# A change to a kernel

A Trainium2 kernel in raw Bass. Each change is traced through the code before it is run; then its result is given, and at the end why.

## The inputs

From the reference program:

~~~python
D_MODEL = 1024
BATCH = 1
SEQ = 1024
DEPTH = 1
DEC_BATCH = 8
DEC_SEQ = 16
PAST_LEN = 1024
CHUNK = 64
WINDOW = 128
HEAD_DIM = 64
N_HEADS_A = D_MODEL // (2 * HEAD_DIM)
N_KV_A = 2
GQA_GROUP = N_HEADS_A // N_KV_A
N_HEADS_B = D_MODEL // (2 * HEAD_DIM)
DK_B = 64
DV_B = 64
Q_A = N_HEADS_A * HEAD_DIM
KV_A = N_KV_A * HEAD_DIM
W_B = N_HEADS_B * DK_B
V_B = N_HEADS_B * DV_B
IN_WIDTH = Q_A + 2 * KV_A + 2 * W_B + 2 * V_B
SPLITS = (Q_A, Q_A + KV_A, Q_A + 2 * KV_A, Q_A + 2 * KV_A + W_B,
          Q_A + 2 * KV_A + 2 * W_B, Q_A + 2 * KV_A + 2 * W_B + V_B)
MIX_WIDTH = Q_A + V_B
N_EXPERTS = 16
N_GROUPS = 4
EXPERTS_PER_GROUP = N_EXPERTS // N_GROUPS
TOP_K = 2
D_EXPERT = D_MODEL // 2
RMS_EPS = 1e-6
NEG_INF = -1e30
kernel_name = 'hymba_swa_sink_hgrn2_grouped_moe_stream_step'
_drawn_inputs = setup_inputs
def setup_inputs(seed: int = 0) -> dict:
    key = jax.random.key(seed)
    ks = jax.random.split(key, 24)
    f32 = jnp.float32
    R = min(WINDOW, PAST_LEN)
    def nrm(k, shape, scale):
        return jax.random.normal(k, shape, f32) * scale
    return {
        'x_prompt': nrm(ks[0], (BATCH, SEQ, D_MODEL), 1.0),
        'x_sample': nrm(ks[1], (DEC_BATCH, DEC_SEQ, D_MODEL), 1.0),
        'cache_k': nrm(ks[2], (DEPTH, DEC_BATCH, R, N_KV_A, HEAD_DIM), 1.0),
        'cache_v': nrm(ks[3], (DEPTH, DEC_BATCH, R, N_KV_A, HEAD_DIM), 1.0),
        'state_hgrn': nrm(ks[4], (DEPTH, DEC_BATCH, N_HEADS_B, DK_B, DV_B), 0.5),
        'c_prompt': nrm(ks[5], (BATCH, D_MODEL), 1.0),
        'c_sample': nrm(ks[6], (DEC_BATCH, D_MODEL), 1.0),
        'w_ada': nrm(ks[7], (DEPTH, D_MODEL, 6 * D_MODEL), 0.5 * D_MODEL ** -0.5),
        'b_ada': nrm(ks[8], (DEPTH, 6 * D_MODEL), 0.02),
        'ln1': 1.0 + nrm(ks[9], (DEPTH, D_MODEL), 0.02),
        'ln2': 1.0 + nrm(ks[10], (DEPTH, D_MODEL), 0.02),
        'w_in': nrm(ks[11], (DEPTH, D_MODEL, IN_WIDTH), D_MODEL ** -0.5),
        'q_norm': 1.0 + nrm(ks[12], (DEPTH, HEAD_DIM), 0.02),
        'k_norm': 1.0 + nrm(ks[13], (DEPTH, HEAD_DIM), 0.02),
        'sinks': nrm(ks[14], (DEPTH, N_HEADS_A), 1.0),
        'lb_param': nrm(ks[15], (DEPTH, N_HEADS_B * DK_B), 0.5),
        'o_norm': 1.0 + nrm(ks[16], (DEPTH, DV_B), 0.02),
        'w_out': nrm(ks[17], (DEPTH, MIX_WIDTH, D_MODEL), MIX_WIDTH ** -0.5),
        'w_router': nrm(ks[18], (D_MODEL, N_EXPERTS), D_MODEL ** -0.5),
        'router_bias': nrm(ks[19], (N_EXPERTS,), 0.01),
        'w_e_gate': nrm(ks[20], (DEPTH, N_EXPERTS, D_MODEL, D_EXPERT), D_MODEL ** -0.5),
        'w_e_up': nrm(ks[21], (DEPTH, N_EXPERTS, D_MODEL, D_EXPERT), D_MODEL ** -0.5),
        'w_e_down': nrm(ks[22], (DEPTH, N_EXPERTS, D_EXPERT, D_MODEL), D_EXPERT ** -0.5),
    }
def setup_inputs(seed=0):
    import zlib
    import numpy as np
    out = dict(_drawn_inputs(seed))
    spreads = {}
    factors = {'ln1': 2.814,
     'q_norm': 22.847,
     'k_norm': 2.798,
     'sinks': 25.248,
     'o_norm': 5.174,
     'cache_v': 4.403,
     'ln2': 6.901,
     'router_bias': 3.51}
    for name, (base, spread) in spreads.items():
        noise = np.random.default_rng([zlib.crc32(name.encode()), seed]).standard_normal(out[name].shape)
        drawn = base * np.exp(spread * noise) if base else spread * noise
        out[name] = __import__('jax').numpy.asarray(drawn.astype(out[name].dtype))
    for name, factor in factors.items():
        out[name] = (out[name] * factor).astype(out[name].dtype)
    return out
~~~

## The kernel

This version passes the check below. Parts that the changes do not touch are left out, as marked.

~~~python
from contextlib import ExitStack
import concourse.bass as bass
from concourse import mybir
F32 = mybir.dt.float32
F32R = mybir.dt.float32r
I32 = mybir.dt.int32
ALU = mybir.AluOpType
ACT = mybir.ActivationFunctionType
AX_X = mybir.AxisListType.X
P = 128
D = 1024
KC = D // P
TP = 8
NT = TP + 1
NB = 8
L = 16
HD = 64
NKV = 2
G = 4
QW = 512
KW = NKV * HD
IN_W = QW + 2 * KW + 4 * QW
CQ, CK, CV, CQB, CFB, CIB, CGB = 0, 512, 640, 768, 1280, 1792, 2304
WIN = 128
NE = 16
# ... lines 26 to 60 left out
TOK_I, TOK_G, TOK_Q, TOK_K, TOK_V = 0, QW, 2 * QW, 3 * QW, 3 * QW + KW
# ... lines 62 to 65 left out
GROUPS = (("i", CIB, QW), ("f", CFB, QW), ("q", CQB, QW), ("kv", CK, 2 * KW), ("qa", CQ, QW), ("g", CGB, QW))
# ... lines 67 to 79 left out
def stream_layer(nc, x, cond, cache_k, cache_v, state_in, w_ada, b_ada, ln1, ln2, w_in, q_norm, k_norm,
                 sinks, o_norm, w_out, w_router, router_bias, w_gate, w_up, w_down,
                 y, k_prompt, v_prompt, s_prompt, k_sample, v_sample, s_sample):
    d = dict(
        x=x, w_out=w_out, w_router=w_router, w_gate=w_gate, w_up=w_up, w_down=w_down, y=y,
# ... lines 85 to 88 left out
    with top:
        def sb(ctx, name, shape, dt=F32):
            return ctx.enter_context(nc.sbuf_tensor(name, shape, dt))
        def sem(name):
            return top.enter_context(nc.semaphore(name))
        b = dict(
            psum=top.enter_context(nc.psum_tensor("psum", [P, 8, 512], F32)), ident=sb(top, "ident", [P, P]),
# ... lines 96 to 99 left out
        with mid:
# ... lines 101 to 107 left out
            b["w_out"] = sb(mid, "w_out_raw", [P, KC, D])
            b["w_ol"] = nc.alloc_sbuf_tensor_at("w_ol", [P, KC, D], F32R, offset=low_at)
            b.update(
                mix_p=sb(mid, "mix_p", [P, 2, KC, P]), w_oh=sb(mid, "w_oh", [P, KC, D], F32R),
                w_r=sb(mid, "w_r", [P, KC, WR]), feat0=sb(mid, "feat0", [P, 4, QW]), tok0=sb(mid, "tok0", [P, TOK]),
                feat0_loaded=sem("feat0_loaded"), tok0_loaded=sem("tok0_loaded"))
            sampling(nc, b, d, sinks, state_in, s_sample)
# ... lines 115 to 120 left out
def load_expert(sp, b, d, e, par, after_gu=None, after_dn=None):
# ... lines 122 to 130 left out
def slope(h):
    return 2.0 ** (-8.0 * (h + 1) / (NKV * G))
def projection(nc, b, d, x, cache_k, cache_v, cond, w_ada, b_ada, ln1, ln2, w_in, q_norm, k_norm, o_norm, k_prompt, v_prompt, k_sample, v_sample):
    psum, ident, level_mask, s_const = b["psum"], b["ident"], b["level_mask"], b["s_const"]
    feat_d, tok_d, mod_rows_d, out_gate_d = d["feat"], d["tok"], d["mod_rows"], d["out_gate"]
    X0, J0, ADA, TURN = 0, 2, 6, 7
    with ExitStack() as ctx:
        def sb(name, shape, dt=F32):
            return ctx.enter_context(nc.sbuf_tensor("p_" + name, shape, dt))
# ... lines 140 to 145 left out
        w_raw = sb("w_raw", [P, 2, KC, QW])
        w_l = nc.alloc_sbuf_tensor_at("p_w_l", [P, 2, KC, QW], F32R, offset=low_at)
        w_h = sb("w_h", [P, 2, KC, QW], F32R)
# ... lines 149 to 159 left out
        mod_a, mod_b = sb("mod_a", [P, 2, KC, NB]), sb("mod_b", [P, 2, KC, NB])
# ... lines 161 to 163 left out
        z = sb("z", [P, 2, QW])
        tok = sb("tok", [P, TOK_RING, QW])
# ... lines 166 to 205 left out
        def _(sp):
            def load_w(g):
# ... lines 208 to 210 left out
                sp.dma_start(w_raw[:, g % 2, :, 0:n], w_in.rearrange("(k p) n -> p k n", p=P)[:, :, a:a + n]).then_inc(w_loaded[g % 2], 16)
# ... lines 212 to 252 left out
            for n, (g, i) in enumerate(JOBS):
# ... lines 254 to 278 left out
                if name == "g" and i == 2:
                    wait_tok_stored(FIRST_JOB[g])
                    sp.dma_start(tok_s[:, TOK_I:TOK_I + QW], tok_d[tile_cols(TP), TOK_I:TOK_I + QW]).then_inc(b["tok_in"], 16)
# ... lines 282 to 296 left out
                else:
                    a = {"i": TOK_I, "qa": TOK_Q, "g": TOK_G}[name]
                    sp.dma_start(tok_d[tile_cols(i), a:a + QW], src).then_inc(done, 16)
# ... lines 300 to 306 left out
        def _(pool):
            link = Chain(pool, s["mask_made"])
            link(pool.memset(ident[:, :], 0.0))
            pool.affine_select(out=ident[:, :], in_=ident[:, :], compare_op=ALU.not_equal, fill=1.0,
# ... lines 311 to 321 left out
            for n, (g, i) in enumerate(JOBS):
# ... lines 323 to 328 left out
                elif name == "qa":
# ... lines 330 to 332 left out
                    pool.tensor_tensor(out.rearrange("p (g k d) -> p k g d", g=G, d=HD),
                                       z[:, z_slot(n), :].rearrange("p (k g d) -> p k g d", k=NKV, d=HD),
                                       bc(bc(norm_w[:, 0, :], 1, G), 1, NKV), ALU.mult).then_inc(s["tok_ready"], 1)
                elif name == "kv":
                    pool.wait_ge(s["t1_ready"], nth(n, "kv", "qa") + 1)
                    pool.tensor_tensor(out[:, 0:KW].rearrange("p (k d) -> p k d", d=HD),
                                       z[:, z_slot(n), 0:KW].rearrange("p (k d) -> p k d", d=HD),
                                       bc(norm_w[:, 1, :], 1, NKV), ALU.mult).then_inc(s["tok_ready"], 1)
# ... lines 341 to 345 left out
        def _(pe):
# ... lines 347 to 352 left out
            def turn_x(t):
# ... lines 354 to 356 left out
                for k in range(KC):
                    last = pe.transpose(psum[:, X0 + k // 4, (k % 4) * P:(k % 4 + 1) * P], x_in[:, t % 2, k * P:(k + 1) * P], ident[:, :])
# ... lines 359 to 361 left out
            for k in range(KC):
                last = pe.transpose(psum[:, TURN, k * NT:(k + 1) * NT], c_row[:, k * P:(k + 1) * P], ident[0:NT, 0:NT])
# ... lines 364 to 370 left out
            for n in range(4):
                last = pe.transpose(psum[:, TURN, n * P:(n + 1) * P], mod4[:, 0, n * P:(n + 1) * P], ident[:, :])
# ... lines 373 to 406 left out
        def _(act):
# ... lines 408 to 412 left out
            def norm(t):
# ... lines 414 to 421 left out
                a(x_in[:, t % 2, :], x_in[:, t % 2, :], ACT.Copy, scale=rs[:, 0:1]).then_inc(s["x_normed"], 1)
            def keep_h(t):
                act.wait_ge(s["h_made"], t + 1)
                a(h_h[:, :, tile_cols(t)], h_tmp[:, :, :], ACT.Copy).then_inc(s["hh_ready"], 1)
            def split(g, part):
# ... lines 427 to 432 left out
                a(w_h[:, g % 2, ks, 0:width], w_raw[:, g % 2, ks, 0:width], ACT.Copy).then_inc(s["wh_ready"], 1)
# ... lines 434 to 439 left out
            for n, (g, i) in enumerate(JOBS):
# ... lines 441 to 450 left out
                if name in ("i", "q"):
# ... lines 452 to 454 left out
                    w = QW if name == "i" else CW
                    ins = a(out[:, 0:w], bank(n)[:, 0:w], ACT.Copy, scale=1.0 if name == "i" else HD ** -0.5)
# ... lines 457 to 491 left out
        def _(dve):
# ... lines 493 to 503 left out
            def split(g, part):
# ... lines 505 to 507 left out
                w = w_raw[:, g % 2, ks, 0:width]
# ... lines 509 to 517 left out
            for kd, cols in ((0, slice(0, 1)), (1, slice(1, NT))):
                for half in range(2):
                    part = slice(4 * half, 4 * half + 4)
                    sh, sc = turned[:, half, :, cols], turned[:, 2 + half, :, cols]
                    if kd == 0:
                        sh, sc = last_bc(sh, NB), last_bc(sc, NB)
                    dve.tensor_copy(mod_b[:, kd, part, :], sh)
                    link(dve.tensor_scalar(mod_a[:, kd, part, :], sc, 1.0, None, ALU.add))
                dve.tensor_tensor(mod_a[:, kd, :, :], mod_a[:, kd, :, :], bc(ln1_t[:, :], 2, NB), ALU.mult).then_inc(s["mod_ready"], 1)
# ... lines 527 to 606 left out
OUT_A, OUT_B, M0, M1, M2, M3, PJ0, PJ1 = range(8)
# ... lines 608 to 612 left out
def sampling(nc, b, d, sinks, state_in, s_sample):
    psum, ident, mix_s = b["psum"], b["ident"], b["mix_p"][:, 1, :, :]
    KS = WIN + L
    BP = NB // 2
    FIRST_LEVEL = LEVELS.index(L // 2)
    NL = len(LEVELS) - FIRST_LEVEL
    with ExitStack() as ctx:
        def sb(name, shape, dt=F32):
            return ctx.enter_context(nc.sbuf_tensor("s_" + name, shape, dt))
        sems = []
        def sem(name):
            sems.append(nc.alloc_semaphore("s_" + name))
            return sems[-1]
        cache_k_sb, cache_v_sb, feat, tok = early_buffers(b)
        v_new = sb("v_new", [L, NB, KW])
        state = sb("state", [P, 4, NB, HD])
        sink = sb("sink", [P, NKV])
        rows_i = sb("rows_i", [P, 4], I32)
# ... lines 631 to 637 stand in the diff
        i_b, gate, qk_n = tok[:, TOK_I:TOK_G], tok[:, TOK_G:TOK_Q], tok[:, TOK_Q:TOK_V]
        q_t = sb("q_t", [P, NB, G * L])
        k_new_t = sb("k_new_t", [P, P])
        cache_t = sb("cache_t", [P, NB, P])
        score = sb("score", [P, NKV, BP, KS])
        top_s, neg_top, sink_e = (sb(n, [P, NKV, BP]) for n in ("top_s", "neg_top", "sink_e"))
        den, rec = sb("den", [P, NKV, BP]), sb("rec", [P, NKV, BP])
        pc_t = sb("pc_t", [P, 8, P])
        pn_t = cache_t[0:L, :, :]
        o_a = sb("o_a", [P, BP, NKV, HD])
        exp_b, k_d, kd_tok, o_n = (sb(n, [P, QW]) for n in "exp_b k_d kd_tok o_n".split())
        gap = sb("gap", [P, NL, QW])
        k_l = gap
        q_l = sb("q_l", [P, NL, QW // 2])
        pair = sb("pair", [P, 2, 4, P])
        row_of = sb("row_of", [P, NB])
        zeros = sb("zeros", [P, D // 2])
        w_oh, w_raw, w_ol, w_r = b["w_oh"], b["w_out"], b["w_ol"], b["w_r"]
        q_m = sb("q_m", [P, 4, NB * (P + L)])
        i_m = sb("i_m", [P, 8, NB, HD])
        new_state = i_m[:, 0:4, :, :]
        o_sq = kd_tok[:, :].rearrange("p (h d) -> p h d", d=HD)
        o_ss, o_rs = sb("o_ss", [P, 8]), sb("o_rs", [P, 8])
        names = """gate_loaded sink_loaded state_loaded vnew_loaded consts act_chain dve_chain pool_chain
            rows_made cache_turned qk_turned cache_t_ready qt_ready expb_ready kgap_ready kexp_ready qe_ready
            gap_ready gap_exp lv_ready diag_mm pair_clear lv_mm pair_ready score_mm
            top_ready probs_ready pc_turned pt_ready pv_mm oa_ready kd_turned kdt_ready im_ready state_mm
            ob_mm osq_ready oss_ready o_rs ob_ready oa_turned ob_turned state_ready stored
            w_out_loaded operands_in zeros_made wh_ready""".split()
        s = {n: sem(n) for n in names}
        ctx.callback(retire, nc, sems)
        block = ctx.enter_context(nc.Block())
        def f4(ap):
            return ap.rearrange("p (c t) -> p c t", t=P)
        def by_request(ap):
            return ap.rearrange("p (n l) -> p n l", l=L)
        @block.sync
        def _(sp):
# ... lines 676 to 694 stand in the diff
                sp.dma_start(d["h2"][ROWS:TABLE, half], zeros[:, :]).then_inc(s["operands_in"], 16)
                sp.dma_start(d["y"][ROWS:TABLE, half], zeros[:, :]).then_inc(s["operands_in"], 16)
# ... lines 697 to 707 stand in the diff
            link = Chain(pool, s["pool_chain"])
            pool.iota(rows_i[:, 0:1], pattern=[[0, 1]], base=0, channel_multiplier=1).then_inc(s["rows_made"], 1)
            pool.iota(dist[:, :], pattern=[[-1, KS]], base=WIN, channel_multiplier=0,
                      allow_small_or_imprecise_dtypes=True).then_inc(s["rows_made"], 1)
            pool.memset(zeros[:, :], 0.0).then_inc(s["zeros_made"], 1)
            link(pool.memset(row_of[:, :], 1.0))
            link(pool.affine_select(out=row_of[:, :], in_=row_of[:, :], compare_op=ALU.is_ge, fill=0.0, base=0,
                                    pattern=[[-L, NB]], channel_multiplier=1))
            link(pool.affine_select(out=row_of[:, :], in_=row_of[:, :], compare_op=ALU.is_ge, fill=0.0, base=L - 1,
                                    pattern=[[L, NB]], channel_multiplier=-1))
            pool.memset(w_r[:, :, NE:WR], 0.0)
            link(pool.memset(q_m[:, :, :], 0.0))
            pool.wait_ge(b["tok_in"], 2 * 16)
            for h in range(8):
                ins = pool.tensor_tensor(i_m[:, h, :, :], bc(i_b[:, h * HD:(h + 1) * HD], 1, NB),
# ... lines 723 to 730 left out
        def _(pe):
# ... lines 732 to 752 left out
            for n in range(NB):
                last = pe.transpose(psum[:, M0 + n // 4, (n % 4) * P:(n % 4 + 1) * P], cache_k_sb[:, n, :], ident[:, :])
# ... lines 755 to 757 left out
            for c in range(5):
                last = pe.transpose(psum[:, M2 + c // 4, (c % 4) * P:(c % 4 + 1) * P], qk_n[:, c * P:(c + 1) * P], ident[:, :])
            last.then_inc(s["qk_turned"], 1)
            level(1)
            pe.wait_ge(s["cache_t_ready"], 1)
            pe.wait_ge(s["qt_ready"], 1)
            for bp in range(BP):
                for new in range(2):
                    for n in (2 * bp, 2 * bp + 1):
                        for kv in range(NKV):
                            r, par = slice(kv * HD, (kv + 1) * HD), n % 2
                            o = psum[par * HD:(par + 1) * HD, M0 + 2 * kv + bp // 2, (bp % 2) * 256:(bp % 2) * 256 + KS]
                            out, keys = (o[:, WIN:KS], k_new_t[r, n * L:(n + 1) * L]) if new else (o[:, 0:WIN], cache_t[r, n, :])
                            last = pe.matmul(out, q_t[r, n, :], keys, start=True, stop=True)
                            if bp == BP - 1 and new and n % 2:
# ... lines 773 to 778 stand in the diff
                last = pe.transpose(psum[:, M0 + n // 4, (n % 4) * P:(n % 4 + 1) * P], score[:, kv, bp, 0:WIN], ident[:, :])
            for n in range(8):
                kv, bp = n // BP, n % BP
                last = pe.transpose(psum[0:L, M2 + n // 4, (n % 4) * P:(n % 4 + 1) * P], score[:, kv, bp, WIN:KS], ident[:, :])
            last.then_inc(s["pc_turned"], 1)
            pe.wait_ge(s["pt_ready"], 2)
            pe.wait_ge(b["cachev_loaded"], 16)
            pe.wait_ge(s["vnew_loaded"], 16)
            for n in range(8):
                kv, bp = n // BP, n % BP
                v = slice(kv * HD, (kv + 1) * HD)
                for par in range(2):
                    q = slice(par * HD, (par + 1) * HD)
                    pe.matmul(psum[q, OUT_A, n * HD:(n + 1) * HD], pc_t[:, n, q], cache_v_sb[:, 2 * bp + par, v], start=True, stop=False)
                for par in range(2):
# ... lines 794 to 803 stand in the diff
            for h in range(8):
                last = pe.matmul(psum[(h % 2) * HD:(h % 2 + 1) * HD, M0 + h // 2, :], kd_tok[:, h * HD:(h + 1) * HD],
                                 i_m[:, h, :, :].rearrange("p n v -> p (n v)"), start=True, stop=True)
            last.then_inc(s["state_mm"], 1)
            pe.wait_ge(s["oa_ready"], 1)
            pe.wait_ge(s["qe_ready"], 1)
            pe.wait_ge(s["state_loaded"], 2 * NB * 16)
            for h in range(8):
                c = slice((h // 2) * HD, (h // 2 + 1) * HD)
                pe.matmul(psum[:, PJ0 + h % 2, c], pair[:, h % 2, h // 2, :], i_b[:, h * HD:(h + 1) * HD],
                          start=(h < 2), stop=False, skip_group_check=True)
            for n in range(NB):
                for h in range(8):
                    r = slice((h % 2) * HD, (h % 2 + 1) * HD)
                    c = slice((h // 2) * HD, (h // 2 + 1) * HD)
                    last = pe.matmul(psum[:, PJ0 + h % 2, c], q_m[r, h // 2, n * P:(n + 1) * P], state[r, h // 2, n, :],
                                     start=False, stop=(n == NB - 1), skip_group_check=True)
                    if n == NB - 1 and h >= 6:
                        last.then_inc(s["ob_mm"], 1)
            for bp in range(BP):
                last = pe.transpose(psum[:, OUT_A, bp * P:(bp + 1) * P], o_a[:, bp, :, :].rearrange("p k d -> p (k d)"), ident[:, :])
            last.then_inc(s["oa_turned"], 1)
            pe.wait_ge(s["ob_ready"], 1)
            for c in range(4):
                last = pe.transpose(psum[:, OUT_B, c * P:(c + 1) * P], o_n[:, c * P:(c + 1) * P], ident[:, :])
            last.then_inc(s["ob_turned"], 1)
        @block.scalar
        def _(act):
            a = nc.scalar.activation
            def split(ks):
                act.wait_ge(s["w_out_loaded"], 3 * 16)
                for k in ks:
                    a(w_oh[:, k, :], w_raw[:, k, :], ACT.Copy).then_inc(s["wh_ready"], 1)
# ... lines 837 to 840 left out
            act.wait_ge(s["consts"], 1)
            for i in range(NL):
                act.wait_ge(s["gap_ready"], i + 1)
                a(gap[:, i, :], gap[:, i, :], ACT.Exp).then_inc(s["gap_exp"], 1)
            a(exp_b[:, :], cum, ACT.Exp).then_inc(s["expb_ready"], 1)
            act.wait_ge(s["cache_turned"], 1)
            a(cache_t[:, :, :], psum[:, M0:M0 + 2, :].rearrange("p a (n t) -> p (a n) t", t=P), ACT.Copy).then_inc(s["cache_t_ready"], 1)
            act.wait_ge(s["qk_turned"], 1)
            a(q_t[:, :, :].rearrange("p n (g l) -> p g n l", g=G), psum[:, M2, :].rearrange("p (g n l) -> p g n l", g=G, l=L), ACT.Copy)
            a(k_new_t[:, :], psum[:, M3, 0:P], ACT.Copy).then_inc(s["qt_ready"], 1)
            act.wait_ge(s["kgap_ready"], 1)
            a(k_d[:, :], k_d[:, :], ACT.Exp).then_inc(s["kexp_ready"], 1)
            act.wait_ge(s["top_ready"], 2)
            for n in range(8):
                kv, bp = n // BP, n % BP
# ... lines 856 to 867 stand in the diff
            inverse_root(o_ss[:, :], o_rs[:, :], HD, Chain(act, s["o_rs"]))
            act.wait_ge(s["oa_turned"], 1)
            for bp in range(BP):
                a(mix_s[:, 0:G, bp * 2 * L:(bp + 1) * 2 * L].rearrange("p g (a l) -> p a g l", a=2),
                  psum[:, OUT_A, bp * P:(bp + 1) * P].rearrange("p (a g l) -> p a g l", a=2, g=G), ACT.Copy)
            act.wait_ge(s["ob_turned"], 1)
            a(mix_s[:, 4:8, :], f4(psum[:, OUT_B, :]), ACT.Copy)
        @block.vector
        def _(dve):
            link = Chain(dve, s["dve_chain"])
            def split(ks):
                for k in ks:
                    dve.wait_ge(s["wh_ready"], k + 1)
                    dve.tensor_tensor(w_ol[:, k, :], w_raw[:, k, :], w_oh[:, k, :].bitcast(F32), ALU.subtract)
            dve.memset(eps[:, :], EPS).then_inc(s["consts"], 1)
# ... lines 883 to 890 left out
            dve.tensor_tensor(by_request(k_d[:, :]), last_bc(by_request(cum)[:, :, L - 1:L], L),
                              by_request(e_k), ALU.add).then_inc(s["kgap_ready"], 1)
            dve.wait_ge(s["diag_mm"], 2)
            dve.tensor_tensor(pair[:, :, :, :].rearrange("p a h t -> p (a h) t"),
                              psum[:, PJ0:PJ0 + 2, :].rearrange("p a (h t) -> p (a h) t", t=P),
                              bc(ident[:, :], 1, 8), ALU.mult).then_inc(s["pair_clear"], 1)
# ... lines 897 to 903 left out
            def place(i):
                h = LEVELS[FIRST_LEVEL + i]
                dve.wait_ge(s["lv_mm"], 2 * (i + 1))
                for a in range(2):
                    out = pair[:, a, :, :].rearrange("p e (n two h) -> p e n two h", two=2, h=h)[:, :, :, 1, :]
                    m = bc(b["level_mask"][:, FIRST_LEVEL + i, :].rearrange("p (n h) -> p n h", h=h).bitcast(I32), 1, 4)
                    src = psum[:, PJ0 + a, 0:4 * HD].rearrange("p (e n h) -> p e n h", e=4, h=h)
                    ins = dve.copy_predicated(out, m, src)
                ins.then_inc(s["pair_ready"], 1)
            place(0)
            dve.wait_ge(s["rows_made"], 2)
            link(dve.tensor_scalar(rows_i[:, 1:2], rows_i[:, 0:1], L - 1, None, ALU.bitwise_and))
            link(dve.tensor_scalar(rows_i[:, 2:3], rows_i[:, 0:1], 4, G - 1, ALU.logical_shift_right, ALU.bitwise_and))
            link(dve.tensor_scalar(rows_i[:, 2:3], rows_i[:, 2:3], -1, 126, ALU.mult, ALU.add))
            link(dve.tensor_scalar(rows_i[:, 2:3], rows_i[:, 2:3], 23, None, ALU.logical_shift_left))
# ... lines 919 to 931 stand in the diff
                for a in range(2):
                    ins = dve.tensor_tensor(score[:, kv, 2 * a:2 * a + 2, :], src[:, a], bc(penalty[:, kv, :], 1, 2), ALU.add)
            link(ins)
            link(dve.tensor_reduce(top_s[:, :, :].rearrange("p k n -> p (k n)"), score[:, :, :, :].rearrange("p k n j -> p (k n) j"),
                                   AX_X, ALU.max))
            dve.wait_ge(s["sink_loaded"], 8 * 16)
            link(dve.tensor_tensor(top_s[:, :, :], top_s[:, :, :], bc(sink[:, :], 2, BP), ALU.max))
            dve.tensor_scalar(neg_top[:, :, :], top_s[:, :, :], -1.0, None, ALU.mult).then_inc(s["top_ready"], 1)
            dve.tensor_tensor(sink_e[:, :, :], bc(sink[:, :], 2, BP), top_s[:, :, :], ALU.subtract).then_inc(s["top_ready"], 1)
            place(2)
            place(3)
            dve.wait_ge(s["probs_ready"], 1)
            link(dve.tensor_tensor(den[:, :, :], den[:, :, :], sink_e[:, :, :], ALU.add))
            link(dve.reciprocal(rec[:, :, :], den[:, :, :]))
            split(range(KC))
            dve.wait_ge(s["pv_mm"], 1)
            dve.tensor_tensor(o_a[:, :, :, :], psum[:, OUT_A, :].rearrange("p (k n d) -> p n k d", k=NKV, d=HD),
                              bc(rec[:, :, :].rearrange("p k n -> p n k"), 3, HD), ALU.mult).then_inc(s["oa_ready"], 1)
            dve.wait_ge(s["state_mm"], 1)
            dve.wait_ge(s["state_loaded"], 2 * NB * 16)
            last = last_bc(by_request(exp_b[:, :])[:, :, L - 1:L], HD)
            old, new = (ap.rearrange("p c n v -> p (c n) v") for ap in (state[:, :, :, :], new_state))
            link(dve.tensor_tensor(new, old, last, ALU.mult))
            dve.tensor_tensor(new, new, psum[:, M0:M0 + 4, :].rearrange("p c (n v) -> p (c n) v", v=HD), ALU.add).then_inc(s["state_ready"], 1)
            dve.wait_ge(s["osq_ready"], 1)
            dve.tensor_reduce(o_ss[:, :], o_sq[:, :, :], AX_X, ALU.add).then_inc(s["oss_ready"], 1)
            dve.wait_ge(s["o_rs"], 2)
            for a in range(2):
                ins = dve.tensor_tensor(o_n[:, :].rearrange("p (c a d) -> p a c d", a=2, d=HD)[:, a],
                                        psum[:, PJ0 + a, 0:4 * HD].rearrange("p (c d) -> p c d", d=HD),
                                        bc(o_rs[:, 4 * a:4 * a + 4], 2, HD), ALU.mult)
            link(ins)
            dve.wait_ge(s["gate_loaded"], 16)
            dve.tensor_tensor(o_n[:, :], o_n[:, :], gate, ALU.mult).then_inc(s["ob_ready"], 1)
def mixing(nc, b, d, x, sinks, s_prompt, router_bias):
    psum, ident, logit = b["psum"], b["ident"], b["logit"]
    OA, OB, M0, M1, S0, S1, W0, W1 = range(8)
# ... lines 969 to 971 left out
    with ExitStack() as ctx:
        def sb(name, shape, dt=F32):
            return ctx.enter_context(nc.sbuf_tensor("m_" + name, shape, dt))
# ... lines 975 to 980 left out
        feat, tok = (b["feat0"], sb("feat1", [P, 4, QW])), (b["tok0"], sb("tok1", [P, TOK]))
# ... lines 982 to 985 left out
        q_t, k_t = sb("q_t", [P, G, P]), sb("k_t", [P, 2 * P])
        v_sb = sb("v_sb", [P, 2, KW])
        dist = sb("dist", [P, 2, 2 * P])
        sink = sb("sink", [P, NKV * G])
        score = sb("score", [P, G, 2 * P])
        p_t = sb("p_t", [P, 2 * G, P])
        top_s, neg_top, sink_e = (sb(n, [P, G]) for n in ("top_s", "neg_top", "sink_e"))
        den, rec = sb("den", [P, NKV, G]), sb("rec", [P, NKV, G])
        part_t, pick_e = sb("part_t", [P, P]), sb("pick_e", [P, NE])
        exp_b, q_e, k_d, kd_tok = (sb(n, [P, QW]) for n in ("exp_b", "q_e", "k_d", "kd_tok"))
        o_n = sb("o_n", [P, QW])
        o_sq = kd_tok[:, :].rearrange("p (h d) -> p h d", d=HD)
        rec_wide = o_n[:, :].rearrange("p (g k d) -> p g k d", g=G, d=HD)
        gap = sb("gap", [P, GAPS, QW])
        prod, head_cols = sb("prod", [P, QW]), sb("head_cols", [P, 2])
        q_l = sb("q_l", [P, 2, QW // 2])
        pair = sb("pair", [P, 2, 4, P])
        state = sb("state", [P, 4, HD])
        o_ss, o_rs = sb("o_ss", [P, 8]), sb("o_rs", [P, 8])
        names = """sinks_loaded table_loaded act_chain dve_chain dist_made eps_made state_ready qk_turned qt_ready
            kgap_ready kexp_ready expb_ready qe_ready v_moved v_ready gap_ready gap_exp lv_ready diag_mm pair_clear lv_mm pair_ready
            prod_ready score_mm top_ready sinkgap_ready probs_ready probs_turned pt_ready pv_mm rec_ready wide_ready kd_turned kdt_ready state_mm
            ob_mm osq_ready oss_ready o_rs ob_ready rec_turned rec_kept mixa_ready ob_turned mixb_ready stored waits_alone
# ... lines 1009 to 1033 left out
        def _(sp):
            def load_tile(t):
                if t >= 2:
                    sp.wait_ge(s["lv_mm"], 2 * NL * (t - 1))
                    sp.wait_ge(s["qe_ready"], t - 1)
                    sp.wait_ge(s["kexp_ready"], t - 1)
# ... lines 1040 to 1057 left out
            for i in range(3):
                sp.dma_start(table[:, i, 0, :], d["mod_rows"][0, i * D:(i + 1) * D].partition_broadcast(P)).then_inc(s["table_loaded"], 16)
                for n in range(NB):
# ... lines 1061 to 1073 left out
            for h in range(2):
                sp.dma_start(s_prompt.rearrange("(c h) k v -> h k c v", h=2)[h], state[h * HD:(h + 1) * HD, :, :]).then_inc(s["stored"], 16)
# ... lines 1076 to 1078 left out
            sp.wait_ge(s["stored"], 2 * 16)
# ... lines 1080 to 1083 left out
        def _(pool):
            pool.iota(dist[:, 0, :], pattern=[[-1, 2 * P]], base=P, channel_multiplier=1,
# ... lines 1086 to 1096 left out
            def widen(t, half):
# ... lines 1098 to 1101 left out
                by_head = rec[:, half, :].rearrange("p (k i) -> p i k", k=NKV)
                pool.tensor_copy(rec_wide[:, 2 * half:2 * half + 2, :, :], bc(by_head, 3, HD)).then_inc(s["wide_ready"], 1)
            for t in range(TP):
# ... lines 1105 to 1119 left out
                if t >= 1:
                    pool.wait_ge(s["kd_turned"], t)
                pool.tensor_tensor(f4(k_d[:, :]), f4(fts(t, EK)), last_bc(f4(fts(t, CUM))[:, :, P - 1:P], P), ALU.add).then_inc(s["kgap_ready"], 1)
# ... lines 1123 to 1135 left out
        def _(pe):
            def turn4(dst, src, done):
                for c in range(4):
                    last = pe.transpose(psum[:, dst, c * P:(c + 1) * P], src[:, c * P:(c + 1) * P], ident[:, :])
# ... lines 1140 to 1158 left out
            def turn_h2(u):
                pe.wait_ge(s["h2_ready"], u + 1)
                for k in range(KC):
                    last = pe.transpose(psum[:, OA + k // 4, (k % 4) * P:(k % 4 + 1) * P], h2[:, k * P:(k + 1) * P], ident[:, :])
# ... lines 1163 to 1175 left out
            def scores(t, a):
# ... lines 1177 to 1179 left out
                for i in range(2):
                    for kv in range(NKV):
# ... lines 1182 to 1184 left out
            def turn_probs(t, a):
                pe.wait_ge(s["probs_ready"], t * 2 + a + 1)
                for half in range(2):
                    for j in range(4):
                        last = pe.transpose(psum[:, S0 + half, j * P:(j + 1) * P], score[:, j, half * P:(half + 1) * P], ident[:, :])
                last.then_inc(s["probs_turned"], 1)
            def values(t, a):
                pe.wait_ge(s["pt_ready"], t * 2 + a + 1)
                pe.wait_ge(s["v_ready"], t + 1)
                for half in range(2):
                    for kv in range(NKV):
# ... lines 1196 to 1199 left out
            def turn_rec(t):
                pe.wait_ge(s["wide_ready"], 2 * t + 2)
                for g in range(G):
                    last = pe.transpose(psum[:, OB, g * P:(g + 1) * P], rec_wide[:, g, :, :].rearrange("p k d -> p (k d)"), ident[:, :])
# ... lines 1204 to 1218 left out
            def turn_qk(t):
# ... lines 1220 to 1222 left out
                qk = toks(t, TOK_Q, QW + KW)
                for c in range(5):
                    last = pe.transpose(psum[:, S0 + c // 4, (c % 4) * P:(c % 4 + 1) * P], qk[:, c * P:(c + 1) * P], ident[:, :])
# ... lines 1226 to 1235 left out
            for t in range(TP):
# ... lines 1237 to 1264 left out
                pe.wait_ge(s["kexp_ready"], t + 1)
                if t:
                    pe.wait_ge(s["logit_ready"], t)
                turn4(OB, k_d, s["kd_turned"])
# ... lines 1269 to 1271 left out
                pe.wait_ge(s["kdt_ready"], t + 1)
                turn_rec(t)
                pe.wait_ge(s["pair_ready"], (t + 1) * NL)
                i_b = toks(t, TOK_I, QW)
                for h in range(8):
                    c = h // 2
                    last = pe.matmul(psum[(h % 2) * HD:(h % 2 + 1) * HD, M1, c * HD:(c + 1) * HD],
                                     kd_tok[:, h * HD:(h + 1) * HD], i_b[:, h * HD:(h + 1) * HD], start=True, stop=True)
# ... lines 1280 to 1288 left out
                for h in range(8):
                    r = slice((h % 2) * HD, (h % 2 + 1) * HD)
                    c = slice((h // 2) * HD, (h // 2 + 1) * HD)
                    last = pe.matmul(psum[:, OA + h % 2, c], q_e[r, (h // 2) * P:(h // 2 + 1) * P], state[r, h // 2, :],
# ... lines 1293 to 1313 left out
        def _(act):
# ... lines 1315 to 1322 left out
            def copy_probs(t, kv):
                act.wait_ge(s["probs_turned"], t * 2 + kv + 1)
                a(p_t[:, :, :], psum[:, S0:S0 + 2, :].rearrange("p a (n t) -> p (a n) t", t=P), ACT.Copy).then_inc(s["pt_ready"], 1)
# ... lines 1326 to 1329 left out
            def high(u, half):
# ... lines 1331 to 1334 left out
                a(lhs_h[:, 4 * half:4 * half + 4, :], mixed(u, half), ACT.Copy).then_inc(s["lhs_h_ready"], 1)
            def keep_ob(t):
                act.wait_ge(s["ob_turned"], t + 1)
                a(mixed(t + 1, 1), f4(psum[:, OB, :]), ACT.Copy).then_inc(s["mixb_ready"], 1)
            def keep_h2(u):
                act.wait_ge(s["h2_turned"], u + 1)
                a(h2_t[:, :, :], psum[:, OA:OA + 2, :].rearrange("p a (k r) -> p (a k) r", r=P), ACT.Copy).then_inc(s["h2t_ready"], 1)
            def keep_parts(u):
                act.wait_ge(s["part_mm"], u + 1)
                a(part_t[:, :], psum[:, OB, 0:P], ACT.Copy).then_inc(s["part_ready"], 1)
# ... lines 1345 to 1358 left out
            def keep_qk(t):
                act.wait_ge(s["qk_turned"], t + 1)
                link = Chain(act, s["act_chain"], t)
                a(q_t[:, :, :], f4(psum[:, S0, :]), ACT.Copy)
                link(a(k_t[:, 0:P], k_t[:, P:2 * P], ACT.Copy))
                a(k_t[:, P:2 * P], psum[:, S1, 0:P], ACT.Copy).then_inc(s["qt_ready"], 1)
# ... lines 1365 to 1370 left out
            for t in range(TP):
# ... lines 1372 to 1380 left out
                a(k_d[:, :], k_d[:, :], ACT.Exp).then_inc(s["kexp_ready"], 1)
# ... lines 1382 to 1398 left out
                act.wait_ge(s["kd_turned"], t + 1)
                a(kd_tok[:, :], psum[:, OB, :], ACT.Copy).then_inc(s["kdt_ready"], 1)
# ... lines 1401 to 1403 left out
                a(mixed(t + 1, 0), f4(psum[:, OB, :]), ACT.Copy).then_inc(s["rec_kept"], 1)
# ... lines 1405 to 1421 left out
        def _(dve):
# ... lines 1423 to 1429 left out
            link(dve.tensor_copy(pick_e[:, :], ident[:, 0:NE]))
            for j in range(1, 4):
                link(dve.tensor_tensor(pick_e[:, :], pick_e[:, :], ident[:, j * WR:j * WR + NE], ALU.add))
            dve.wait_ge(s["dist_made"], 1)
            link(dve.scalar_tensor_tensor(out=dist[:, 1, :], in0=dist[:, 0, :], scalar=-1.0, in1=dist[:, 0, :],
                                          op0=ALU.mult, op1=ALU.max))
            dve.memset(dist[0:HD, 1, P + HD:2 * P], FAR)
            link(dve.memset(dist[HD:P, 1, 0:HD], FAR))
            link(dve.tensor_copy(dist[:, 0, :], dist[:, 1, :]))
            link(dve.memset(dist[:, 0, 0:P], FAR))
            dve.memset(state[:, :, :], 0.0).then_inc(s["state_ready"], 1)
# ... lines 1441 to 1453 left out
            def place(t, i):
                h = LEVELS[i]
                dve.wait_ge(s["lv_mm"], 2 * (t * NL + i + 1))
                alone(dve)
                for a in range(2):
                    out = pair[:, a, :, :].rearrange("p e (n two h) -> p e n two h", two=2, h=h)[:, :, :, 1, :]
                    m = bc(b["level_mask"][:, i, :].rearrange("p (n h) -> p n h", h=h).bitcast(I32), 1, 4)
                    src = psum[:, M0 + a, 0:4 * HD].rearrange("p (e n h) -> p e n h", e=4, h=h)
                    last = dve.copy_predicated(out, m, src)
                last.then_inc(s["pair_ready"], 1)
            def by_kv(ap):
                return ap.rearrange("p (k i) -> p k i", k=NKV)
            def tops(t, half):
                dve.wait_ge(s["score_mm"], t * 2 + half + 1)
                for j in range(4):
                    kv, i = j // 2, j % 2
                    ins = dve.scalar_tensor_tensor(out=score[:, j, :], in0=dist[:, min(t, 1), :], scalar=-slope(kv * G + 2 * half + i),
# ... lines 1471 to 1518 left out
            def heads_normed(t):
# ... lines 1520 to 1528 left out
                dve.tensor_tensor(o_n[:, :], o_n[:, :], toks(t, TOK_G, QW), ALU.mult).then_inc(s["ob_ready"], 1)
            for t in range(TP):
# ... lines 1531 to 1535 left out
                dve.tensor_tensor(pair[:, :, :, :], last_bc(psum[:, M0, 0:8].rearrange("p (c a) -> p a c", a=2).unsqueeze(3), P),
                                  bc(bc(ident[:, :], 1, 4), 1, 2), ALU.mult).then_inc(s["pair_clear"], 1)
# ... lines 1538 to 1540 left out
                place(t, 0)
# ... lines 1542 to 1544 left out
                place(t, 1)
# ... lines 1546 to 1550 left out
                place(t, 2)
# ... lines 1552 to 1555 left out
                place(t, 3)
                decayed(t, 5)
                place(t, 4)
# ... lines 1559 to 1562 left out
                place(t, 5)
                place(t, 6)
# ... lines 1565 to 1570 left out
                link(dve.tensor_tensor(state[:, :, :], state[:, :, :],
                                       last_bc(f4(exp_b[:, :])[:, :, P - 1:P], HD), ALU.mult))
                dve.tensor_tensor(state[:, :, :], state[:, :, :], psum[:, M1, 0:4 * HD].rearrange("p (c v) -> p c v", v=HD),
# ... lines 1574 to 1586 left out
def route(nc, b, d):
    psum, ident = b["psum"], b["ident"]
    with ExitStack() as ctx:
        def sb(name, shape, dt=F32):
            return ctx.enter_context(nc.sbuf_tensor("q_" + name, shape, dt))
# ... lines 1592 to 1608 left out
        place = sb("place", [P, NT, NE])
# ... lines 1610 to 1659 left out
        def _(act):
# ... lines 1661 to 1663 left out
            nc.scalar.activation(entry[:, :, 1, :], gate[:, :, :], ACT.Copy).then_inc(s["gate_high"], 1)
# ... lines 1665 to 1677 left out
        def _(dve):
# ... lines 1679 to 1718 left out
            link(dve.tensor_tensor(place[:, :, :], psum[:, 0, 0:NT * NE].rearrange("p (t e) -> p t e", e=NE),
                                   through[:, :, :].rearrange("p e t -> p t e"), ALU.add))
            link(dve.scalar_tensor_tensor(out=place[:, :, :], in0=bc(first[:, :], 1, NT), scalar=float(P), in1=place[:, :, :],
                                          op0=ALU.mult, op1=ALU.add))
            link(dve.tensor_tensor(chosen[:, :, :, :], pick[:, :, :, :], bc(place[:, :, :], 1, 2), ALU.mult))
# ... lines 1724 to 1757 left out
            dve.tensor_scalar(b["list_kind"][:, :], kind[:, :], NB, None, ALU.min)
            link(dve.tensor_copy(b["list_gate"][:, :], psum[:, 2, SLOTS:2 * SLOTS]))
            link(dve.tensor_tensor(b["list_gate"][:, :], b["list_gate"][:, :], psum[:, 2, 2 * SLOTS:3 * SLOTS], ALU.add))
def experts(nc, b, d):
    psum, ident = b["psum"], b["ident"]
    KD = DE // P
    FIRST_PART = 5
    with ExitStack() as ctx:
        def sb(name, shape, dt=F32):
            return ctx.enter_context(nc.sbuf_tensor("e_" + name, shape, dt))
# ... lines 1768 to 1784 left out
        gathered, gates_in, stored = (by_parity(n) for n in ("gathered", "gates_in", "stored"))
# ... lines 1786 to 1807 left out
        def stored_before(eng, t, par, i):
            if not isinstance(t, int):
                eng.wait_ge(stored[1 - par], i * 16)
# ... lines 1811 to 1823 left out
        def _(pool):
# ... lines 1825 to 1843 left out
            def step(t, par, i):
# ... lines 1845 to 1847 left out
                if not is_first(t):
                    stored_before(pool, t, par, i)
                    index(to_now[1 - par], b["list_row"][:, one(t - 1)], t * 3 + 4)
                    if not (isinstance(t, int) and t < 2):
                        pool.wait_ge(stored[par], (i + (1 - par)) * 16)
# ... lines 1853 to 1855 left out
                    pool.indirect_dma_start(out=d["y"], out_offset=bass.IndirectOffsetOnAxis(ap=to_now[1 - par][:, 0:1], axis=0),
                                            in_=y_s[:, 1 - par, :], in_offset=None, compute_op=ALU.add).then_inc(stored[1 - par], 16)
# ... lines 1858 to 1863 left out
            pool.wait_ge(stored[0], (end + 1) // 2 * 16)
            alone()
            pool.wait_ge(stored[1], end // 2 * 16)
# ... lines 1867 to 1875 left out
        def _(pe):
# ... lines 1877 to 1882 left out
            def turn_x(t, par, nth):
                pe.wait_ge(gathered[par], nth * 16)
                for k in range(KC):
                    last = pe.transpose(psum[:, 2 + k // 4, (k % 4) * P:(k % 4 + 1) * P], x_g[:, par, :].rearrange("p (r k) -> p k r", k=KC)[:, k, :], ident[:, :])
# ... lines 1887 to 1918 left out
            def turn_u(t):
                pe.wait_ge(s["u_ready"], t + 1)
                for k in range(KD):
                    last = pe.transpose(psum[:, 4, k * P:(k + 1) * P], u.rearrange("p (r k) -> p k r", k=KD)[:, k, :], ident[:, :])
# ... lines 1923 to 1933 left out
        def _(act):
            act.sem_inc(s["y_ready"], 1)
            def keep_x(t):
                act.wait_ge(s["x_turned"], t + 1)
                nc.scalar.activation(x_h[:, :, :], psum[:, 2:4, :].rearrange("p a (k r) -> p (a k) r", r=P), ACT.Copy).then_inc(s["xh_ready"], 1)
# ... lines 1939 to 1941 left out
            def split_gu(e, ks):
                for k in ks:
# ... lines 1944 to 1946 left out
                    nc.scalar.activation(w_h[:, :, k, :], part(w_gu, bass.ds(e % 2, 1), k), ACT.Copy).then_inc(s["wh_ready"], 1)
            def split_dn(e, t):
# ... lines 1949 to 1952 left out
                for k in range(KD):
                    act.sem_inc(s["waits_alone"], 1)
                    slot = bass.ds(e % 2, 1)
                    nc.scalar.activation(row_of(w_dh, slot, k), row_of(w_dn, slot, k), ACT.Copy).then_inc(s["wdh_ready"], 1)
            def keep_u(t):
# ... lines 1958 to 1960 left out
                nc.scalar.activation(u_h[:, :, :], psum[:, 4, :].rearrange("p (k r) -> p k r", r=P), ACT.Copy).then_inc(s["uh_ready"], 1)
# ... lines 1962 to 2034 left out
_OUTS = [(TABLE, D), (P, KW), (P, KW), (8, HD, HD), (P, KW), (P, KW), (NB, 8, HD, HD)]
def kernel(**inputs):
# ... lines 2037 to 2041 left out
    arrays = {
        "x": np.concatenate([a["x_prompt"].reshape(-1, D), a["x_sample"].reshape(-1, D), np.zeros((P, D), np.float32)]),
        "cond": np.concatenate([a["c_prompt"], a["c_sample"]]),
        "cache_k": a["cache_k"][0].reshape(NB, WIN, KW),
        "cache_v": a["cache_v"][0].reshape(NB, WIN, KW),
        "state_in": a["state_hgrn"][0],
        **{k: a[k][0] for k in ("w_ada", "b_ada", "ln1", "ln2", "w_in", "q_norm", "k_norm", "sinks", "o_norm", "w_out")},
# ... lines 2049 to 2056 left out
    y, kp, vp, sp, ks, vs, ss = (r[f"out_{i}"] for i in range(len(_OUTS)))
    return (y[:TP * P].reshape(1, TP * P, D), y[TP * P:ROWS].reshape(NB, L, D), kp.reshape(1, 1, P, NKV, HD),
            vp.reshape(1, 1, P, NKV, HD), sp.reshape(1, 1, 8, HD, HD), ks.reshape(1, NB, L, NKV, HD),
            vs.reshape(1, NB, L, NKV, HD), ss.reshape(1, NB, 8, HD, HD))
~~~

## The check

Each version is built for the chip and then run in the instruction-level simulator with its race detector on. The run must end, and the outputs must be finite and agree with the reference within bounds. A version can fail by a data race, a semaphore race, a deadlock, NaN or inf, wrong values, a read of memory that it has not written, or a refusal by the build. The simulator fills memory that was never written with NaN and refuses most reads of bytes that still belong to an earlier tile.

## Change 1, to the kernel above

~~~diff
--- before.py
+++ after.py
@@ -631,7 +631,6 @@
         frame = sb("frame", [P, 1])
         slope_p = sb("slope_p", [P, 1])
         dist = sb("dist", [P, KS])
-        dist_n = sb("dist_n", [P, KS])
         penalty = sb("penalty", [P, NKV, KS])
         eps = sb("eps", [P, 1])
         cum, e_k, k_b, q_b = (feat[:, i, :] for i in (CUM, EK, KB, QB))
@@ -676,19 +675,19 @@
             rows = slice(TP * P, NT * P)
             sp.dma_start(v_new[:, :, :], d["tok"][rows, TOK_V:TOK].rearrange("(n l) w -> l n w", l=L)).then_inc(s["vnew_loaded"], 16)
             sp.dma_start(tok[:, TOK_G:TOK_Q], d["tok"][rows, TOK_G:TOK_Q]).then_inc(s["gate_loaded"], 16)
+            for kv in range(NKV):
+                sp.dma_start(w_raw[kv * HD:(kv + 1) * HD, 0:G, :],
+                             d["w_out"][kv * G * HD:(kv + 1) * G * HD, :].rearrange("(g d) n -> d g n", d=HD)).then_inc(s["w_out_loaded"], 16)
             with nc.allow_non_contiguous_dma("one sink a row"):
                 for par in range(2):
                     for g in range(G):
                         r = slice(par * HD + g * L, par * HD + (g + 1) * L)
                         sp.dma_start(sink[r, :], sinks.rearrange("(k g) -> g k", g=G)[g].partition_broadcast(L)).then_inc(s["sink_loaded"], 16)
-            for n in range(NB):
+            sp.dma_start(w_raw[:, G:KC, :], d["w_out"][QW:2 * QW, :].rearrange("(c p) n -> p c n", p=P)).then_inc(s["w_out_loaded"], 16)
+            for c in range(4):
                 for h in range(2):
-                    sp.dma_start(state[h * HD:(h + 1) * HD, :, n, :],
-                                 state_in[n].rearrange("(c h) k v -> h k c v", h=2)[h]).then_inc(s["state_loaded"], 16)
-            for kv in range(NKV):
-                sp.dma_start(w_raw[kv * HD:(kv + 1) * HD, 0:G, :],
-                             d["w_out"][kv * G * HD:(kv + 1) * G * HD, :].rearrange("(g d) n -> d g n", d=HD)).then_inc(s["w_out_loaded"], 16)
-            sp.dma_start(w_raw[:, G:KC, :], d["w_out"][QW:2 * QW, :].rearrange("(c p) n -> p c n", p=P)).then_inc(s["w_out_loaded"], 16)
+                    sp.dma_start(state[h * HD:(h + 1) * HD, c, :, :],
+                                 state_in[:, 2 * c + h].rearrange("n k v -> k n v")).then_inc(s["state_loaded"], 16)
             sp.dma_start(w_r[:, :, 0:NE], d["w_router"].rearrange("(k p) n -> p k n", p=P)).then_inc(s["operands_in"], 16)
             sp.wait_ge(s["zeros_made"], 1)
             for half in (slice(0, D // 2), slice(D // 2, D)):
@@ -697,11 +696,11 @@
             load_feat(sp, d, 0, b["feat0"], b["feat0_loaded"])
             load_tok(sp, d, 0, b["tok0"], b["tok0_loaded"])
             sp.wait_ge(s["state_ready"], 1)
-            for n in range(NB):
+            for c in range(4):
                 for h in range(2):
-                    sp.dma_start(s_sample[n].rearrange("(c h) k v -> h k c v", h=2)[h],
-                                 new_state[h * HD:(h + 1) * HD, :, n, :]).then_inc(s["stored"], 16)
-            sp.wait_ge(s["stored"], 16 * 16)
+                    sp.dma_start(s_sample[:, 2 * c + h].rearrange("n k v -> k n v"),
+                                 new_state[h * HD:(h + 1) * HD, c, :, :]).then_inc(s["stored"], 16)
+            sp.wait_ge(s["stored"], 8 * 16)
             sp.wait_ge(s["operands_in"], 5 * 16)
         @block.gpsimd
         def _(pool):
@@ -773,6 +772,10 @@
                                 last.then_inc(s["score_mm"], 1)
             level(2)
             level(3)
+            pe.wait_ge(s["kexp_ready"], 1)
+            for c in range(4):
+                last = pe.transpose(psum[:, OUT_B, c * P:(c + 1) * P], k_d[:, c * P:(c + 1) * P], ident[:, :])
+            last.then_inc(s["kd_turned"], 1)
             pe.wait_ge(s["probs_ready"], 1)
             for n in range(8):
                 kv, bp = n // BP, n % BP
@@ -794,10 +797,6 @@
                     q = slice(par * HD, (par + 1) * HD)
                     last = pe.matmul(psum[q, OUT_A, n * HD:(n + 1) * HD], pn_t[:, n, q], v_new[:, 2 * bp + par, v], start=False, stop=True)
             last.then_inc(s["pv_mm"], 1)
-            pe.wait_ge(s["kexp_ready"], 1)
-            for c in range(4):
-                last = pe.transpose(psum[:, OUT_B, c * P:(c + 1) * P], k_d[:, c * P:(c + 1) * P], ident[:, :])
-            last.then_inc(s["kd_turned"], 1)
             pe.wait_ge(s["kdt_ready"], 1)
             pe.wait_ge(s["im_ready"], 1)
             pe.wait_ge(s["pair_ready"], NL)
@@ -856,12 +855,12 @@
                 a(score[:, kv, bp, :], score[:, kv, bp, :], ACT.Exp, bias=neg_top[:, kv, bp:bp + 1],
                   accum_out=den[:, kv, bp:bp + 1])
             a(sink_e[:, :, :], sink_e[:, :, :], ACT.Exp).then_inc(s["probs_ready"], 1)
+            act.wait_ge(s["kd_turned"], 1)
+            a(kd_tok[:, :], psum[:, OUT_B, :], ACT.Copy).then_inc(s["kdt_ready"], 1)
             act.wait_ge(s["pc_turned"], 1)
             a(pc_t[:, :, :], psum[:, M0:M0 + 2, :].rearrange("p a (n t) -> p (a n) t", t=P), ACT.Copy).then_inc(s["pt_ready"], 1)
             a(pn_t[:, :, :], psum[0:L, M2:M2 + 2, :].rearrange("p a (n t) -> p (a n) t", t=P), ACT.Copy).then_inc(s["pt_ready"], 1)
             split(range(KC))
-            act.wait_ge(s["kd_turned"], 1)
-            a(kd_tok[:, :], psum[:, OUT_B, :], ACT.Copy).then_inc(s["kdt_ready"], 1)
             act.wait_ge(s["ob_mm"], 2)
             a(o_sq[:, :, :].rearrange("p (a c) d -> p a (c d)", a=2), psum[:, PJ0:PJ0 + 2, 0:4 * HD], ACT.Square).then_inc(s["osq_ready"], 1)
             act.wait_ge(s["oss_ready"], 1)
@@ -919,13 +918,12 @@
             dve.tensor_copy(frame[:, :], rows_i[:, 1:2])
             link(dve.tensor_copy(slope_p[:, :], rows_i[:, 2:3].bitcast(F32)))
             link(dve.tensor_scalar(dist[:, :], dist[:, :], frame[:, 0:1], None, ALU.add))
-            link(dve.tensor_scalar(dist_n[:, :], dist[:, :], -1.0, None, ALU.mult))
-            link(dve.tensor_tensor(dist[:, :], dist[:, :], dist_n[:, :], ALU.max))
+            place(1)
+            link(dve.scalar_tensor_tensor(out=dist[:, :], in0=dist[:, :], scalar=-1.0, in1=dist[:, :], op0=ALU.mult, op1=ALU.max))
             link(dve.tensor_scalar(dist[:, :], dist[:, :], slope_p[:, 0:1], None, ALU.mult))
             for kv in range(NKV):
                 ins = dve.tensor_scalar(penalty[:, kv, :], dist[:, :], -slope(kv * G) / slope(0), None, ALU.mult)
             link(ins)
-            place(1)
             dve.wait_ge(s["score_mm"], 2)
             for kv in range(NKV):
                 src = psum[:, M0 + 2 * kv:M0 + 2 * kv + 2, :].rearrange("p a (b n) -> p a b n", b=2)[:, :, :, 0:KS]
~~~

### Trace

1. The hunks, in the diff's order.
 - Hunk 1 drops the SBUF tensor `dist_n` ([P, KS]).
 - Hunk 2, sync queue: the two `w_out` loads into `w_raw[:, 0:G]` move before the sink loads, and the third moves after them. The state loads become a loop over `c` in 0..3 and `h` in 0..1, into `state[h*HD:(h+1)*HD, c, :, :]`, on `state_loaded`.
 - Hunk 3, sync queue: the `s_sample` stores are likewise by `c, h`, and the final wait on `stored` falls from 16 * 16 to 8 * 16.
 - Hunks 4 and 5, tensor queue: the four transposes of `k_d` into bank OUT_B move from after `pv_mm` to after `level(3)`, with the wait on `kexp_ready` and the increment of `kd_turned`.
 - Hunk 6, scalar queue: the copy OUT_B → `kd_tok` moves from after `split` to right after `probs_ready`.
 - Hunk 7, vector queue: two instructions through `dist_n` become one `scalar_tensor_tensor`, and `place(1)` moves two instructions earlier.

2. Hunk 1: does any name `dist_n` survive? Its only printed uses are the two lines hunk 7 removes. The change frees KS * 4 = 144 * 4 = 576 bytes a partition, so space only improves.

3. Hunk 2, the `w_out` loads. The increments are two from `for kv in range(NKV)` and one from the load of `w_raw[:, G:KC, :]`, so 3 * 16 = 48. The scalar engine's `split` waits `act.wait_ge(s["w_out_loaded"], 3 * 16)`, which only the full set meets. The destinations are chunks 0..3 on partition halves 0..63 and 64..127, then chunks 4..7, all disjoint. Issue order among them carries no meaning, since one wait covers all three.

4. Hunk 2, sink loads: still 2 * 4 = 8 transfers and 128 on `sink_loaded`, against `dve.wait_ge(s["sink_loaded"], 8 * 16)`. The count agrees.

5. Hunk 2, state loads, shapes. First trip c=0, h=0: the destination is `state[0:64, 0, :, :]`, shape [64, 8, 64]; the source `state_in[:, 0]` is [8, 64, 64], rearranged to k n v, shape [64, 8, 64]. Middle trip c=2, h=1: head 5 into partitions 64..127, column block 2. Last trip c=3, h=1: head 7 into partitions 64..127, column block 3. The old form sent head 2c+h to the same place through `"(c h) k v -> h k c v"`, so the mapping is unchanged. The last dimension is a contiguous run of 64 floats, and partitions come from dim 0 alone.

6. Hunk 2, state loads, counts. Question: do the waits on `state_loaded` match the new number of transfers? The old loop ran `for n in range(NB)` with two halves: 8 * 2 = 16 transfers, 256 in total. The new loop runs 4 * 2 = 8 transfers, each `.then_inc(s["state_loaded"], 16)`: after the first the total is 16, after the fourth 64, after the last 128. The tensor queue has `pe.wait_ge(s["state_loaded"], 2 * NB * 16)`, which is 2 * 8 * 16 = 256. The vector queue has the same line before the state update. No hunk touches either line. The Trainium skill's DMA page says a transfer adds its full count of 16 on completion however many engines it uses, so fewer larger transfers do not make up the difference.

7. Could another increment reach that semaphore? It is allocated inside `sampling` from `names`, and the old 16 transfers alone supplied exactly the 256 required. The sync block's remaining transfers in the diff increment other semaphores. Some lines of the other engines are left out, but no printed line elsewhere increments `state_loaded`. The value therefore stops at 128.

8. Following the stop. The tensor engine passes `oa_ready` and `qe_ready`, if met, and stays at 256 on `state_loaded`; `ob_mm` is never raised. The vector engine, after `state_mm`, stays at its own 256, so `state_ready` is never raised. The sync queue waits at `sp.wait_ge(s["state_ready"], 1)`, and the scalar engine at `act.wait_ge(s["ob_mm"], 2)`. Nothing remaining can raise 128 to 256.

9. Hunk 3: the stores mirror the loads, 8 transfers into distinct heads, and 8 * 16 = 128 matches the new wait. This constant was lowered while those of step 6 were not.

10. Hunks 4 to 6. Could the earlier `k_d` turn collide with something before the hang? It writes OUT_B, bank 1; the value products write OUT_A, bank 0, the scores M0..M3, banks 2..5. `place` reads PJ0 and PJ1, banks 6 and 7. The lines inside `level` are left out, so their banks are not all seen. `pe.wait_ge(s["kexp_ready"], 1)` travels with the transposes and orders the read of `k_d`. The copy out is held by `act.wait_ge(s["kd_turned"], 1)`.

11. Does the new scalar-queue order close a cycle? `kd_turned` comes from transposes that precede the tensor engine's wait on `probs_ready`; they stand behind `level(3)`, as that wait did before, and add only the wait on `kexp_ready`, which the scalar engine raised earlier. The copy then goes ahead, and `pc_turned` follows from `probs_ready`. No cycle. The later `kd_tok` users, the state products and `o_sq`, keep their waits on `kdt_ready` and `ob_mm`.

12. Hunk 7: max(-1 * dist, dist) is the absolute value, the same result as before. The operands are three SBUF views of one tensor over the same partitions with an immediate scalar, and `mixing` uses the same form. The preceding and following `dist` instructions stay linked; the body of `Chain` is not shown. `place(1)` waits `lv_mm` at 4, supplied by `level(1)`, which the tensor engine issues before the scores, so the earlier place does not depend on what follows it.

13. Weighing. The build has no visible ground to refuse, and the moved transposes and copies keep their orderings, with the unseen body of `level` as the small remainder. The fault of step 6 holds on every schedule: two engines require 256 from a semaphore whose supply is 128. The forecast is that the run stops with the tensor and vector engines waiting on `state_loaded` and the sync and scalar queues behind them.

Verdict before the run: it deadlocks (chance of passing: 3 in 100).

### Result

The version deadlocked.

~~~text
DeadlockException: Deadlock detected!
simulate(): machine quiescent with 48 timeline(s) still parked — deadlock:
  core 0 I-3390: parked on SemWait { wait: SyncWait { sync_type: semaphore, id: 150, ant_name: Some("s_state_ready"), wait_mode: sem_ge_imm, wait_value: Some(1), wait_reg: None }, receive_overhead_ns: 0 }
  core 0 I-3599: parked on SemWait { wait: SyncWait { sync_type: semaphore, id: 110, ant_name: Some("s_state_loaded"), wait_mode: sem_ge_imm, wait_value: Some(256), wait_reg: None }, receive_overhead_ns: 29 }
  core 0 I-3725: parked on SemWait { wait: SyncWait { sync_type: semaphore, id: 143, ant_name: Some("s_ob_mm"), wait_mode: sem_ge_imm, wait_value: Some(2), wait_reg: None }, receive_overhead_ns: 8 }
[cut]
~~~

## Trying a fix

Step 6 found it. In the printed part of the message, I-3599 is parked on `s_state_loaded` at 256 against a supply of 128; I-3390 (`s_state_ready`, 1) and I-3725 (`s_ob_mm`, 2) are behind it. The rest is cut. Both printed 256 waits need 8 * 16.

~~~diff
--- before.py
+++ after.py
@@ -807,5 +807,5 @@
             pe.wait_ge(s["oa_ready"], 1)
             pe.wait_ge(s["qe_ready"], 1)
-            pe.wait_ge(s["state_loaded"], 2 * NB * 16)
+            pe.wait_ge(s["state_loaded"], 8 * 16)
             for h in range(8):
                 c = slice((h // 2) * HD, (h // 2 + 1) * HD)
@@ -947,5 +947,5 @@
                               bc(rec[:, :, :].rearrange("p k n -> p n k"), 3, HD), ALU.mult).then_inc(s["oa_ready"], 1)
             dve.wait_ge(s["state_mm"], 1)
-            dve.wait_ge(s["state_loaded"], 2 * NB * 16)
+            dve.wait_ge(s["state_loaded"], 8 * 16)
             last = last_bc(by_request(exp_b[:, :])[:, :, L - 1:L], HD)
             old, new = (ap.rearrange("p c n v -> p (c n) v") for ap in (state[:, :, :, :], new_state))
~~~

Four column blocks by two halves give eight transfers and 128, so each wait is met only when all of `state` has landed. The patch adds no instruction and no memory. The remaining risk is a fault the deadlock hid. The printed waits look sound, so a pass is likely. Chance of passing: 90 in 100.

The patched version passed the check.

The pass confirms that 8 * 16 on both queues ends the deadlock, and that the moved `k_d` transposes, the `kd_tok` copy and the earlier `place(1)` hold in the simulator; the patched version was not run on a chip. The patch cures the fault: each wait still asks for all eight loads. It gives up no overlap and no part of the change. The two hunks ran together, so neither was tested alone. The two other parked waits that the message prints are not both behind I-3599: `s_ob_mm` is raised by the tensor queue and `s_state_ready` by the vector queue, and each of these queues has its own wait for 256, of which the printed part shows one.

## Why change 1 failed

The deciding rule is arithmetic in the code: a wait for at least a count is never met when every increment of its semaphore together falls short of it. Before the change the loop over `NB` and two halves issued 16 transfers, which supplied exactly what `2 * NB * 16` asked on both queues. A chip would hang too (not run).

The trace in hindsight. The forecast was right, by the real cause. Steps 6, 7 and 8 decided it and hold. Step 1 miscounts one distance, without effect on the forecast: `place(1)` now precedes the `scalar_tensor_tensor`, the slope product and the two `penalty` products, four instructions and not two. Step 10 left the banks used inside `level` open, and step 12 the body of `Chain`, both in left-out lines. The patched version keeps the moved `k_d` transposes, the earlier `kd_tok` copy and the `scalar_tensor_tensor`, and passed, which settles those doubts for the simulator only.

To carry over. When a loop of DMA transfers is regrouped so that their number changes, recount transfers times 16 and compare it with every wait on that semaphore on every engine, not only the wait beside the edited loop.
